# A change to a kernel

A Trainium2 kernel in Tile. Each change is traced through the code before it is run; then its result is given, and at the end why.

## The inputs

From the reference program:

~~~python
D_MODEL = 2048
BATCH = 1
SEQ = 512
DEPTH = 1
HEAD_DIM = 128
N_HEADS_A = 8
N_HEADS_B = 8
D_A = N_HEADS_A * HEAD_DIM
D_B = N_HEADS_B * HEAD_DIM
D_MIX = D_A + D_B
Q_RANK = 512
IDX_HEADS = 16
IDX_DIM = 64
TOPK_MAX = 256
N_BUCKETS = 32
MAX_DISTANCE = 128
Q_BLOCK = 128
N_GROUPS = 4
EXPERTS_PER_GROUP = 8
N_EXPERTS = N_GROUPS * EXPERTS_PER_GROUP
EXPERT_TOPK = 2
D_EXPERT = 512
MOE_BLOCK = 128
N_MOD = 6
EPS = 1e-6
IN_COLS = (Q_RANK, HEAD_DIM, HEAD_DIM, IDX_DIM, IDX_HEADS, D_B, D_B, D_B)
D_IN = sum(IN_COLS)
kernel_name = "hymba_dsa_stickbreak_hmoe_layer"
_drawn_inputs = setup_inputs
def setup_inputs(seed: int = 0) -> dict:
    key = jax.random.key(seed)
    ks = jax.random.split(key, 24)
    f = jnp.float32
    nrm = lambda k, shape, s: jax.random.normal(k, shape, f) * s
    L, D = DEPTH, D_MODEL
    return {
        "x": nrm(ks[0], (BATCH, SEQ, D), 1.0),
        "c": nrm(ks[1], (BATCH, D), 1.0),
        "w_mod": nrm(ks[2], (L, D, N_MOD * D), 0.5 * D ** -0.5),
        "b_mod": nrm(ks[3], (L, N_MOD * D), 0.02),
        "ln1_g": 1.0 + nrm(ks[4], (L, D), 0.02),
        "w_in": nrm(ks[5], (L, D, D_IN), D ** -0.5),
        "q_norm_g": 1.0 + nrm(ks[6], (L, Q_RANK), 0.02),
        "w_q_up": nrm(ks[7], (L, Q_RANK, D_A + IDX_HEADS * IDX_DIM), Q_RANK ** -0.5),
        "q_gain": 1.0 + nrm(ks[8], (L, HEAD_DIM), 0.02),
        "k_gain": 1.0 + nrm(ks[9], (L, HEAD_DIM), 0.02),
        "rel_bias": nrm(ks[10], (N_BUCKETS, N_HEADS_A), 0.5),
        "gn_a": 1.0 + nrm(ks[11], (L, D_A), 0.02),
        "gn_b": 1.0 + nrm(ks[12], (L, D_B), 0.02),
        "w_out": nrm(ks[13], (L, D_MIX, D), D_MIX ** -0.5),
        "ln2_g": 1.0 + nrm(ks[14], (L, D), 0.02),
        "router_g": nrm(ks[15], (L, D, N_GROUPS), D ** -0.5),
        "router_e": nrm(ks[16], (L, D, N_EXPERTS), D ** -0.5),
        "w_gate": nrm(ks[17], (L, N_EXPERTS, D, D_EXPERT), D ** -0.5),
        "w_up": nrm(ks[18], (L, N_EXPERTS, D, D_EXPERT), D ** -0.5),
        "w_down": nrm(ks[19], (L, N_EXPERTS, D_EXPERT, D), D_EXPERT ** -0.5),
    }
def setup_inputs(seed=0):
    import zlib
    import numpy as np
    out = dict(_drawn_inputs(seed))
    spreads = {}
    factors = {'ln1_g': 4.006,
     'q_norm_g': 4.74,
     'q_gain': 8.0,
     'k_gain': 8.0,
     'gn_a': 8.0,
     'gn_b': 7.873,
     'ln2_g': 4.507}
    for name, (base, spread) in spreads.items():
        noise = np.random.default_rng([zlib.crc32(name.encode()), seed]).standard_normal(out[name].shape)
        drawn = base * np.exp(spread * noise) if base else spread * noise
        out[name] = __import__('jax').numpy.asarray(drawn.astype(out[name].dtype))
    for name, factor in factors.items():
        out[name] = (out[name] * factor).astype(out[name].dtype)
    return out
~~~

## The kernel

This version passes the check below. Parts that the changes do not touch are left out, as marked.

~~~python
import math
from contextlib import ExitStack
import numpy as np
import concourse.bass as bass
import concourse.tile as tile
from concourse import mybir
from concourse.bass import ds
from concourse._compat import with_exitstack
F32 = mybir.dt.float32
F32R = mybir.dt.float32r
BF = mybir.dt.bfloat16
I32 = mybir.dt.int32
AF = mybir.ActivationFunctionType
OP = mybir.AluOpType
AX = mybir.AxisListType
PSUM = bass.MemoryType.PSUM
P = 128
S = 512
D = 2048
HD = 128
NA = 848
NE = 32
EPS = 1e-6
NEG = -1e30
SEL = -3e38
CAP = 64
# ... lines 27 to 34 stand in the diff
RATES = (1.2, 1.4, 1.1, 1.5, 0.6, 0.95, 0.2, 0.8, 0.65)
# ... lines 36 to 42 stand in the diff
    def __init__(self, n):
        self.q, self.owed, self.k = [[] for _ in range(n)], 0.0, 0
    def add(self, lane, *gs):
        self.q[lane] += gs
    def tick(self, n=1.0):
        self.owed += n * len(self.q)
        while self.owed >= 1:
            self.owed -= 1
            q = self.q[self.k]
            self.k = (self.k + 1) % len(self.q)
            if q and next(q[0], StopIteration) is StopIteration:
# ... lines 54 to 60 left out
def tile_hybrid_layer(ctx: ExitStack, tc, A, out, dbg=None):
    nc = tc.nc
    x, xT, w_mod, w_in, w_q_up, rel_bias, w_out = (
        A[k] for k in ("x", "xT", "w_mod", "w_in", "w_q_up", "rel_bias", "w_out"))
    w_gate, w_up, w_down = A["w_gate"], A["w_up"], A["w_down"]
    sm = ctx.enter_context(tc.tile_pool(name="sm", bufs=1))
    big = ctx.enter_context(tc.tile_pool(name="big", bufs=23))
    ps = ctx.enter_context(tc.tile_pool(name="ps", bufs=4, space=PSUM))
    ctx.enter_context(tc.manual_schedule())
    def slot(shape, dt=F32, name="b"):
        t = big.tile(shape, dt, name=name, tag="b")
        return t
    def bank(tag, name, dt=F32):
        t = ps.tile([P, 512], dt, name=name, tag=tag)
        return t
    V, G, T, SC, Q = nc.vector, nc.gpsimd, nc.tensor, nc.scalar, nc.sync
    def act(o, i, f=AF.Copy, **kw):
        return SC.activation(o, i, f, **kw)
    def mm(o, l, r, start, stop, skip=False):
        return T.matmul(o, l, r, start=start, stop=stop, skip_group_check=skip)
    def debug(name, ap):
        if dbg is not None and name in dbg:
            G.dma_start(dbg[name], ap)
    def k2(shape, name, dt=F32):
        t = sm.tile(shape, dt, name=name, tag="k2", bufs=4)
        return t
    vecs = sm.tile([P, NV], F32, name="vecs")
    cst = sm.tile([P, NC_], F32, name="cst")
    ohd = k2([32, 384], "ohd")
    relb = sm.tile([32, 8], F32, name="relb")
    Q.dma_start(vecs, A["vecs"])
    xt = []
    def load_x(c):
        t = slot([P, 4, S], name=f"xt{c}")
# ... lines 95 to 97 left out
    G.dma_start(cst, A["cst"])
    G.dma_start(ohd, A["ohd"])
    G.dma_start(relb, rel_bias)
    ident = cst[:, C_ID:C_ID + 128]
# ... lines 102 to 105 left out
    ones, mones = (t.to_broadcast([P, P]) for t in (one1, mone1))
# ... lines 107 to 109 left out
    cmask = cst[:, C_CM:C_CM + 128]
    ustrict = cst[:, C_US:C_US + 128]
# ... lines 112 to 116 left out
    V.tensor_scalar(sil, sil, 1.0, None, op0=OP.add)
    V.reciprocal(sil, sil)
    V.tensor_tensor(sil, sil, vecs[:, V_C:V_C + 16], op=OP.mult)
    def rstd(o, i, n):
        act(o, i, AF.Ln, scale=1.0 / n, bias=eps)
        act(o, o, AF.Exp, scale=-0.5)
        t = sm.tile(list(o.shape), F32, name="rt", tag="tmp", bufs=3)
        V.scalar_tensor_tensor(t, i, n * EPS, o, op0=OP.add, op1=OP.mult)
        V.scalar_tensor_tensor(t, t, 1.0 / n, o, op0=OP.mult, op1=OP.mult)
        V.tensor_scalar(t, t, -0.5, 1.5, op0=OP.mult, op1=OP.add)
        V.tensor_tensor(o, o, t, op=OP.mult)
# ... lines 128 to 138 left out
    def src(it):
        k = it[0]
        if k == "m":
            _, v, c, q = it
            if c is None:
                return w_mod_v[:, q, v * D:v * D + D], [P, D]
            o, n, r = PIECES[c]
            return w_mod_v[:, r * q:r * q + r, v * D + o:v * D + o + n], [P, r, n]
        if k == "A":
            _, c, h = it
            return w_in_v[c][:, h, :, 0:NA], [P, 2, NA]
        if k == "B":
            _, n, c = it
# ... lines 152 to 154 left out
        if k == "O":
            _, c, q = it
# ... lines 157 to 161 left out
        if it[1] >= NE - 2:
            return w_dc_v[it[1]][..., 512 * it[2]:512 * it[2] + 512], [P, 4, 512]
        return w_d_v[it[1], it[2]], [P, D]
    PIECES = tuple((256 * d, 256, 8) for d in range(8))
    items = []
    def halves(w):
        return [w] if w[0] == "A" else [w + (0,), w + (1,)]
    for d, (o, n, r) in enumerate(PIECES):
        mod = [("m", v, d, q) for v in (SH1, SC1) for q in range(16 // r)]
        es = [(o // 512, o % 512 // 256 + e) for e in range(n // 256)]
        wa, wb = ([k + e for e in es] for k in (("A",), ("B", 2)))
# ... lines 173 to 177 left out
    def spread(ws, n):
        ws = [p for w in ws for p in halves(w)]
        for k, w in enumerate(ws):
            items.append(w)
            for _ in range(n * (k + 1) // len(ws) - n * k // len(ws)):
# ... lines 183 to 185 left out
    work.update({f"O{k}": [("O", c, q) for q in range(a, b)] for k, (c, a, b) in enumerate(OSEG)})
# ... lines 187 to 189 left out
    n_phase1 = len(items)
    for n in range(NE // 2):
        items += [(k, 2 * n + r, c) for k in "gud" for c in range(4) for r in range(2)]
    raw, begun, n_loaded = {}, set(), 0
    def load_to(n):
        nonlocal n_loaded
        while n_loaded < min(n, len(items)):
            it = items[n_loaded]
            n_loaded += 1
            if it[0] in "BQO":
                it = it[:-1]
                if it in begun:
                    continue
                begun.add(it)
            ap, shape = src(it)
            t = slot(shape, name="w_" + "_".join(map(str, it)))
            if it[0] == "B":
                for e in range(2):
                    Q.dma_start(t[:, e], ap[:, e])
            else:
                Q.dma_start(t, ap)
            raw[it] = t
# ... lines 212 to 220 left out
    def gemv(acc, w, s, cut, first):
        lo, hi = slice(0, cut), slice(cut, acc.shape[-1])
        if first:
            V.tensor_scalar(acc[:, lo], w[:, lo], s, None, op0=OP.mult)
            act(acc[:, hi], w[:, hi], AF.Identity, scale=s)
        else:
            V.scalar_tensor_tensor(acc[:, lo], w[:, lo], s, acc[:, lo], op0=OP.mult, op1=OP.add)
            act(w[:, hi], w[:, hi], AF.Identity, scale=s)
            G.tensor_tensor(acc[:, hi], acc[:, hi], w[:, hi], op=OP.add)
    def mod_chunk(v, c, q, lag):
        w = raw.pop(("m", v, c, q))
        if c is None:
            if q == 0:
                accs[v] = slot([P, D], name=f"accv{v}")
                if v in (G1, G2):
                    G.memset(accs[v], 0.0)
                    G.dma_start(accs[v][0:1], A["b_gate"][int(v == G2):int(v == G2) + 1])
# ... lines 238 to 243 left out
        if q == 0:
            accs[v, c] = k2([P, n], f"acc{v}{c}") if v == SH1 and c else bank("at", f"md{v}{c}")
        acc = accs[v, c]
        for i in range(r):
            s = sil[:, r * q + i:r * q + i + 1]
            if v == SC1 or c == 0:
                k = 32 * (i % 4)
                mm(acc[k:k + 32, :n], s.to_broadcast([P, 32]), w[:, i], q == 0 and i < 4, r * q + i >= 12, True)
            else:
                gemv(acc, w[:, i], s, n * SHARE // 16, q == 0 and i == 0)
    def first_cols(c):
        o, n, _ = PIECES[c]
        return n // 256, slice(o // 128, (o + n) // 128)
    def turned(v, c):
        pb = accs.pop((v, c))
        e, k = first_cols(c)
        row = sm.tile([P, 256 * e], F32, name="row", tag="tmp", bufs=3)
        act(row, pb[:, :256 * e])
        yield
        for m in range(e):
            for j in range(2):
                T.transpose(pb[:, 256 * m + 128 * j:256 * m + 128 * j + 128],
                            row[:, 256 * m:256 * m + 256].rearrange("r (p j) -> r j p", j=2)[:, j], ident)
        dst, bo = ((sh1, V_SH1), (a1, V_SC1))[v == SC1]
        V.tensor_reduce(dst[:, k], pb[:, :256 * e].rearrange("p (j i r) -> p j r i", i=4, r=32)[:, :, 0], axis=AX.X, op=OP.add)
        V.tensor_tensor(dst[:, k], dst[:, k], vecs[:, bo + k.start:bo + k.stop], op=OP.add)
        if v == SC1:
            V.scalar_tensor_tensor(a1[:, k], a1[:, k], 1.0, vecs[:, V_LN1 + k.start:V_LN1 + k.stop],
                                   op0=OP.add, op1=OP.mult)
    def sh1_done(c):
        pb, acc = bank("at", f"sh1{c}"), accs.pop((SH1, c))
        e, k = first_cols(c)
        l = acc.rearrange("p (m q j) -> p m j q", m=e, j=2)
        for m in range(e):
            for j in range(2):
                for q in range(4):
                    qs = slice(32 * q, 32 * q + 32)
                    mm(pb[qs, 2 * m + j:2 * m + j + 1], l[:, m, j, qs], one1, True, True)
        V.tensor_tensor(sh1[:, k], pb[:, :2 * e], vecs[:, V_SH1 + k.start:V_SH1 + k.stop], op=OP.add)
    def mod_done(v, c, acc):
        pb = bank("at", f"md{v}{c}")
        if v in (G1, G2):
            mm(pb, ones, acc, True, True)
            act(acc, pb)
            rowv[v] = accs[v]
            return
        l = acc.rearrange("p (q j) -> p j q", j=4)
        for j in range(4):
            for q in range(4):
                qs = slice(32 * q, 32 * q + 32)
                mm(pb[qs, j:j + 1], l[:, j, qs], one1, True, True)
        cs = slice(4 * c, 4 * c + 4)
        bo, dst = {SC2: (V_SC2, a2), SH2: (V_SH2, sh2)}[v]
        V.tensor_tensor(dst[:, cs], pb[:, :4], vecs[:, bo + 4 * c:bo + 4 * c + 4], op=OP.add)
        if v == SC2:
            V.scalar_tensor_tensor(dst[:, cs], dst[:, cs], 1.0, vecs[:, V_LN2 + 4 * c:V_LN2 + 4 * c + 4],
                                   op0=OP.add, op1=OP.mult)
    hH, hL = [], []
    def split(src_t, shape, name):
        h, l = slot(shape, F32R, name=name + "H"), slot(shape, F32R, name=name + "L")
        act(h, src_t)
        V.tensor_tensor(l, src_t, h.bitcast(F32), op=OP.subtract)
        return h, l
    def make_h(c, j):
        if j == 0:
            hH.append(slot([P, 4, S], F32R, name=f"h{c}H"))
            hL.append(slot([P, 4, S], F32R, name=f"h{c}L"))
# ... lines 311 to 319 left out
    def w_chunk(it):
        if it[0] == "A":
# ... lines 322 to 325 left out
        t = slot([P, 2, 2, 512], F32R, name="hl")
# ... lines 327 to 332 left out
    def advance(it, lag):
        nonlocal n_done
        target = it if isinstance(it, int) else items.index(it)
        while n_done <= target:
            load_to(n_done + 1 + AHEAD)
# ... lines 338 to 343 left out
        load_to(n_done + AHEAD)
    rb = sm.tile([P, S], F32, name="rb", tag="rb", bufs=2)
    pss = bank("at", "xss")
# ... lines 347 to 349 left out
    load_to(6)
    for c in range(4):
        sq = slot([P, 4, S], name=f"xsq{c}")
        act(sq, xt[c], AF.Square)
        sr = sm.tile([P, S], F32, name="sqr", tag="tmp", bufs=3)
        V.tensor_reduce(sr, sq.rearrange("p j t -> p t j"), axis=AX.X, op=OP.add)
        mm(pss, ones, sr, c == 0, c == 3)
    rstd(rb, pss, D)
    def times_rb(c, js, eng):
        for j in js:
            eng.tensor_tensor(xt[c][:, j], xt[c][:, j], rb, op=OP.mult)
    times_rb(0, range(2), V)
    for c in (2, 3):
        times_rb(c, range(4), G)
    pb = bank("at", "b31")
    mm(pb[:8, :384], relb, ohd, True, True)
    brow = k2([8, 384], "brow")
# ... lines 367 to 369 left out
    V.tensor_copy(identb, ident)
    V.tensor_scalar(smaskb, ustrict, -NEG, NEG, op0=OP.mult, op1=OP.add)
    V.tensor_scalar(negU, ustrict, -1.0, None, op0=OP.add)
    dram = ctx.enter_context(tc.tile_pool(name="dram", bufs=1, space=bass.MemoryType.DRAM))
    bd = dram.tile([8, 384], F32, name="bd")
    G.dma_start(bd, brow)
    tb = []
    def make_tb():
        hank = slot([P, 8, 256], name="hank")
        G.dma_start(hank, bass.AP(tensor=bd.tensor, offset=bd.offset, ap=[[1, P], [384, 8], [1, 256]]))
# ... lines 380 to 404 left out
    def piece(d):
        o, n, _ = PIECES[d]
# ... lines 407 to 409 left out
        A, B = ({e: HL.pop(k + (e,)) for e in es} for k in (("A", c), ("B", 2, c)))
        first, last = d == 0, d == len(PIECES) - 1
# ... lines 412 to 423 left out
        pb = bank("at", "ka")
# ... lines 425 to 477 left out
    for _ in prepare(0):
# ... lines 479 to 483 left out
        for _ in piece(d):
            next(nxt, None)
        for _ in nxt:
# ... lines 487 to 492 left out
    def chain_a():
        pc = bank("at", "cqss")
# ... lines 495 to 522 left out
        V.scalar_tensor_tensor(kp, kp, kq, rk, op0=OP.mult, op1=OP.mult)
# ... lines 524 to 537 left out
    def main_b(n, c, h):
        wH, wL = HL.pop(("B", n, c, h))
        if c == 0 and h == 0:
            mbanks["b"] = [bank("mm", f"B{n}{i}") for i in range(4)]
        pm = mbanks["b"]
        for i in range(4):
            for jj in range(2):
                j = 2 * h + jj
                first, last = c == 0 and j == 0, c == 3 and j == 3
                a, b = hH[c][:, j], hL[c][:, j]
                s = slice(128 * i, 128 * i + 128)
                if n < 4:
                    mm(pm[i], wH[:, jj, s], a, first, False)
                    mm(pm[i], wH[:, jj, s], b, False, False)
                    mm(pm[i], wL[:, jj, s], a, False, last)
                else:
                    mm(pm[i], a[:, s], wH[:, jj], first, False)
                    mm(pm[i], a[:, s], wL[:, jj], False, False)
                    mm(pm[i], b[:, s], wH[:, jj], False, last)
            if c == 3 and h == 1:
                lst = (qb, kb, vb)[n // 2]
                if i == 0:
                    lst[n % 2] = slot([P, 4, S], name=f"B{n}")
# ... lines 561 to 567 left out
    def main_q(n, h):
        wH, wL = HL.pop(("Q", n, h))
        if h == 0:
            mbanks["b"] = [bank("mm", f"Q{n}{i}") for i in range(4)]
        pm = mbanks["b"]
        for i in range(4):
            for jj in range(2):
                j = 2 * h + jj
                a, b = cqH[0][:, j], cqL[0][:, j]
                s = slice(128 * i, 128 * i + 128)
# ... lines 578 to 580 left out
            if h == 1:
                lst = qi if n >= 2 else qa
                if i == 0:
                    lst[n % 2] = slot([P, 4, S], name=f"Q{n}")
# ... lines 585 to 588 left out
    def q_norm(n):
        pq = bank("at", "qss")
        for i in range(4):
            sq = sm.tile([P, S], F32, name="qsq", tag="tmp", bufs=3)
# ... lines 593 to 602 left out
    def index(i):
        W = 128 * (i + 1)
        sel[i] = acc = k2([P, W], f"sel{i}")
        G.memset(acc[:, :W - 128], 0.0)
        G.tensor_copy(acc[:, W - 128:], cmask)
        for hh in range(16):
            pb = bank("at", "ix")
            r = slice(64 * (hh % 2), 64 * (hh % 2) + 64)
            mm(pb[:, :W], qi[hh // 8][r, (hh // 2) % 4, 128 * i:128 * i + 128], kidx[r, :W], True, True)
            yield
            rt = sm.tile([P, S], F32, name="rt", tag="tmp", bufs=3)
            act(rt[:, :W], pb[:, :W], AF.Relu, scale=absw[:, i, hh:hh + 1])
            V.scalar_tensor_tensor(acc, rt[:, :W], sgnw[:, i, hh:hh + 1], acc, op0=OP.mult, op1=OP.add)
        debug(f"score{i}", acc)
        indexed[i] = True
        yield
    def topk(i):
# ... lines 620 to 622 left out
        acc = sel[i]
        for r in range(16):
            m8 = sm.tile([P, 8], F32, name="m8", tag="m8", bufs=2)
            V.max(out=m8, in_=acc)
            V.match_replace(out=acc, in_to_replace=m8, in_values=acc, imm_value=SEL)
            yield
        V.tensor_scalar(acc, acc, SEL, NEG, op0=OP.not_equal, op1=OP.mult)
        selected[i] = True
        yield
    def dsa(i, hp):
        W = 128 * (i + 1)
        ts = slice(128 * i, 128 * i + 128)
# ... lines 635 to 637 left out
        both = slot([P, 2, 2, S], name="lg")
        lg, pT = both[:, 0], both[:, 1].rearrange("p a b -> p (a b)").rearrange("p (b n) -> p b n", b=4)
        nm = sm.tile([P, 6], F32, name="nm", tag="nm", bufs=2)
        mk = cmask if i == 0 else sel[i]
        for hh in range(2):
            pb = bank("at", "lgp")
            mm(pb[:, :W], qa[g][:, h0 + hh, ts], kp[:, :W], True, True)
            yield
            V.scalar_tensor_tensor(lg[:, hh, :W], pb[:, :W], rq[:, g, h0 + hh, i:i + 1], mk,
                                   op0=OP.mult, op1=OP.add)
# ... lines 648 to 651 left out
        V.reduce_max(out=nm[:, 0:2], in_=lg[:, :, :W], axis=AX.X, negate=True)
        yield
        for hh in range(2):
            act(lg[:, hh, :W], lg[:, hh, :W], AF.Exp, bias=nm[:, hh:hh + 1], accum_out=nm[:, 2 + hh:3 + hh])
# ... lines 656 to 660 left out
        for b in range(0, i + 1, 2):
            n = min(2, i + 1 - b)
            pb = bank("at", "pTp")
            for k in range(n):
                for hh in range(2):
                    T.transpose(pb[:, 256 * k + 128 * hh:256 * k + 128 * hh + 128],
                                lg[:, hh, 128 * (b + k):128 * (b + k) + 128], ident)
# ... lines 668 to 670 left out
        po = bank("at", "po")
        for b in range(i + 1):
            mm(po[:, :256], nat[:, b, 0:128], pT[:, b], b == 0, b == i)
        yield
        act(qa[g][:, h0:h0 + 2, ts], po[:, :256].rearrange("p (h t) -> p h t", h=2))
# ... lines 676 to 678 left out
    pk = [slice(o, o + 512 - 128 * j) for j, o in enumerate((0, 512, 896, 1152))]
    todo, weighed = list(range(8)), []
    def stick(h):
# ... lines 682 to 684 left out
        buf = slot([P, 1664], name="st")
        tot = buf[:, 1152:1664]
        for js in ((2, 3), (1,), (0,)):
            o = pk[js[0]].start
            at = {j: slice(pk[j].start - o, pk[j].stop - o) for j in js}
            n = at[js[-1]].stop
            z = bank("at", "z")[:, :n]
            for j in js:
                zj = z[:, at[j]]
# ... lines 694 to 703 left out
            if js == (2, 3):
                mm(z[:, 128:256], mones, e[:, 256:384], False, False, True)
                G.tensor_tensor(tot[:, 384:], e[:, 128:256], e[:, 256:384], op=OP.add)
            else:
                mm(z[:, 128:], mones, tot[:, 128 * js[0] + 128:], False, False, True)
            for j in js:
                mm(z[:, at[j]], negU, e[:, at[j]], False, j == js[-1], True)
            if js == (1,):
                G.tensor_tensor(tot[:, 256:], tot[:, 256:], e[:, 128:], op=OP.add)
            if js[0]:
                G.tensor_copy(tot[:, 128 * js[0]:128 * js[0] + 128], e[:, 0:128])
# ... lines 715 to 718 left out
    def stick_pv(h, buf):
        g, hh = divmod(h, 4)
        po = bank("at", "pob")
        for j in (3, 2, 1, 0):
            mm(po[:, 128 * j:], vb[g][:, j, 128 * hh:128 * hh + 128], buf[:, pk[j]], j == 3, j == 0, True)
        yield
        act(qb[g][:, hh], po)
        if ssb[g] is None:
            ssb[g] = k2([P, S], f"ssb{g}")
            act(ssb[g], po, AF.Square)
        else:
            t = sm.tile([P, S], F32, name="sqt", tag="tmp", bufs=3)
            act(t, po, AF.Square)
            G.tensor_tensor(ssb[g], ssb[g], t, op=OP.add)
# ... lines 733 to 738 left out
    def sticks(left=0):
        while stick_left[0] > left:
            if weighed and vb_done[weighed[0][0] // 4]:
                yield from stick_pv(*weighed.pop(0))
            elif len(todo) > left and opened[0] < room() and kb_done[todo[0] // 4] and qb_done[todo[0] // 4]:
                yield from stick(todo.pop(0))
# ... lines 745 to 748 left out
    def norm_o(n, o, gn):
        while (dsa_left, stick_left)[n][0]:
            yield
        if n == 0:
            ss = [k2([P, S], "ssa")]
            act(ss[0], o[0][:, 0], AF.Square)
            for h in range(1, 8):
                sq = sm.tile([P, S], F32, name="osq", tag="tmp", bufs=3)
                act(sq, o[h // 4][:, h % 4], AF.Square)
                G.tensor_tensor(ss[0], ss[0], sq, op=OP.add)
# ... lines 759 to 763 left out
        pb = bank("at", f"on{n}")
        for g, sq in enumerate(ss):
            mm(pb, ones, sq, g == 0, g == len(ss) - 1)
        r = sm.tile([P, S], F32, name=f"ro{n}", tag="rb", bufs=2)
# ... lines 768 to 770 left out
        for g in range(2):
            while not h_left[0] <= 2:
                yield
            h, l = (slot([P, 4, S], F32R, name=f"o{n}{g}{z}") for z in "HL")
            for hh in range(5):
                if hh < 4:
                    k = gn + 4 * g + hh
                    V.scalar_tensor_tensor(o[g][:, hh], o[g][:, hh], vecs[:, k:k + 1], r, op0=OP.mult, op1=OP.mult)
# ... lines 779 to 792 left out
    def steps(name, rate):
        for it in (it for it in main if it[0] + str(it[1]) == name):
# ... lines 795 to 798 left out
            for _ in (main_b if it[0] == "B" else main_q)(*it[1:]):
# ... lines 800 to 810 left out
    low_eng[0] = G
# ... lines 812 to 824 left out
    x1 = []
    ssx = sm.tile([P, 4, 4], F32, name="ssx")
    Rs = slot([P, 2, 16, 36], name="router")
    R0, R3 = Rs[:, 0], Rs[:, 1]
    G.dma_start(R0, A["router"].rearrange("p (j n) -> p j n", j=16))
    rowb = sm.tile([P, 36], F32, name="rowb")
    rt = [None]
    def router_b():
        pb = bank("at", "rowb")
        for j in range(16):
            mm(pb[:, :36], sh2[:, j:j + 1].to_broadcast([P, P]), R0[:, j], j == 0, j == 15)
        V.tensor_copy(rowb, pb[:, :36])
    def router_w():
        V.tensor_tensor(R3, R0, a2[:, :, None].to_broadcast([P, 16, 36]), op=OP.mult)
        rt[0] = bank("at", "router")
    def main_o(c, q, h, start, stop):
        wH, wL = HL.pop(("O", c, q, h))
        if start:
            mbanks["b"] = [bank("mm", f"O{c}{i}") for i in range(4)]
        if q == 0 and h == 0:
            xc = slot([P, 4, 512], name=f"x1_{c}")
            Q.dma_start(xc, x_v[:, :, 512 * c:512 * c + 512])
            x1.append(xc)
        pm = mbanks["b"]
        oH, oL = oS[q // 2, q % 2]
        for t in range(4):
            ts = slice(128 * t, 128 * t + 128)
            for jj in range(2):
                j = 2 * h + jj
                first, last = start and jj == 0, stop and jj == 1
                mm(pm[t], oH[:, j, ts], wH[:, jj], first, False)
                mm(pm[t], oH[:, j, ts], wL[:, jj], False, False)
                mm(pm[t], oL[:, j, ts], wH[:, jj], False, last)
            if (c, q, h) == (3, 3, 1):
                add_up(c, t, pm, V)
                if t:
                    turn(c, t - 1)
                if t > 1:
                    route(c, t - 2)
            yield
        if stop:
            if c == 3:
                turn(c, 3)
                route(c, 2)
# ... lines 869 to 880 stand in the diff
    def add_up(c, t, pm, eng):
# ... lines 882 to 887 stand in the diff
            T.transpose(pt[:, 128 * j:128 * j + 128], x1[c][:, t].rearrange("p (k j) -> p j k", j=4)[:, j], ident)
        x1T[t] = sm.tile([P, S], F32, name="x1T", tag="rb", bufs=2)
        act(x1T[t], pt)
        jk = sm.tile([P, S], F32, name="jk", tag="tmp", bufs=3)
        act(jk, x1[c][:, t], AF.Square, accum_out=ssx[:, t, c:c + 1])
    def route(c, t):
        for j in range(4):
            mm(rt[0][:, 36 * t:36 * t + 36], x1T[t][:, 128 * j:128 * j + 128], R3[:, 4 * c + j],
               c == 0 and t == 0 and j == 0, c == 3 and t == 3 and j == 3, True)
    def resid(c):
# ... lines 898 to 907 left out
        debug(f"x1_{c}", x1[c])
    seg_of = {("O", c, q, h): k for k, (c, a, b) in enumerate(OSEG) for q in range(a, b) for h in range(2)}
# ... lines 910 to 912 left out
    for k, it in enumerate(main_os):
        if it == ("O", 0, 2, 0):
            lanes.until(lambda: (1, 1) in oS)
        if k == len(main_os) - 1:
            advance(n_phase1 - 1, 1)
            lanes.drain()
        advance(main_os[min(k + 1, len(main_os) - 1)], LAG)
        for _ in main_o(*it[1:], it in starts, it in ends):
            lanes.tick(RATES[5 + min(seg_of[it], 3)])
        if k < len(main_os) - 1:
            later_run()
    lanes.drain()
    load_to(n_phase1 + 15)
    def st(shape, name):
        return sm.tile(shape, F32, name=name)
    lgt = k2([P, 4, 36], "lgt")
    V.tensor_tensor(lgt, rt[0][:, :144].rearrange("p (t e) -> p t e", t=4), r2[:, :, None].to_broadcast([P, 4, 36]),
                    op=OP.mult)
    V.tensor_tensor(lgt, lgt, rowb[:, None, :].to_broadcast([P, 4, 36]), op=OP.add)
    debug("lgt", lgt)
    gl, le = lgt[:, :, 0:4], lgt[:, :, 4:36].rearrange("p t (g e) -> p t g e", g=4)
    scratch, used = k2([P, 512], "scratch"), [0]
    def part(shape):
        n, o = math.prod(shape[1:]), used[0]
        used[0] += n
        v = scratch[:, o:o + n]
        return v if len(shape) == 2 else v.rearrange("p (a b) -> p a b", a=shape[1])
    def bc(v, n):
        return v[:, :, None].to_broadcast([P, 4, n])
    def exps(o, i, m, n, name):
        z = part([P, 4])
        V.tensor_tensor(o, i, bc(m, n), op=OP.subtract)
        act(o, o, AF.Exp)
        V.tensor_reduce(z, o, axis=AX.X, op=OP.add)
        V.reciprocal(z, z)
        return z
    def first_max(oh, m, i, order, n, name):
        V.reduce_max(out=m, in_=i, axis=AX.X)
        V.tensor_tensor(oh, i, bc(m, n), op=OP.is_equal)
        V.tensor_tensor(oh, oh, order[:, None, :].to_broadcast([P, 4, n]), op=OP.mult)
# ... lines 953 to 967 stand in the diff
    tmp = sm.tile([P, 4, 4, 8], F32, name="lsel", tag="tmp", bufs=3)
    V.tensor_tensor(tmp, le, ohg[:, :, :, None].to_broadcast([P, 4, 4, 8]), op=OP.mult)
    l8, p8 = part([P, 4, 8]), part([P, 4, 8])
    V.tensor_reduce(l8, tmp.rearrange("p t g e -> p t e g"), axis=AX.X, op=OP.add)
    oh1, oh2, m1, m2 = part([P, 4, 8]), part([P, 4, 8]), part([P, 4]), part([P, 4])
    first_max(oh1, m1, l8, d8, 8, "fm1")
    V.scalar_tensor_tensor(p8, oh1, NEG, l8, op0=OP.mult, op1=OP.add)
    first_max(oh2, m2, p8, d8, 8, "fm2")
    M = k2([P, 3, 4, 32], "M")
    for i, oh in enumerate((oh1, oh2)):
        V.tensor_tensor(M[:, i].rearrange("p t (g e) -> p t g e", g=4),
                        ohg[:, :, :, None].to_broadcast([P, 4, 4, 8]),
                        oh[:, :, None, :].to_broadcast([P, 4, 4, 8]), op=OP.mult)
    V.tensor_tensor(M[:, 2], M[:, 0], M[:, 1], op=OP.add)
    pp = bank("at", "pos")
    mm(pp[:, :128], ustrict, M[:, 2].rearrange("p t e -> p (t e)"), True, False, True)
    for u in range(4):
        mm(pp[:, 32 * u + 32:160], ones, M[:, 2, u:u + 1].to_broadcast([P, 4 - u, 32]), False, u == 3, True)
    while deferred:
        later_run()
    posE = sm.tile([P, 4, 32], F32, name="posE", tag="tmp", bufs=3)
    V.tensor_tensor(posE, pp[:, :128].rearrange("p (t e) -> p t e", t=4),
                    cst[:, None, C_EI:C_EI + 32].to_broadcast([P, 4, 32]), op=OP.add)
    key = st([P, 2, 4], "key")
    for i in range(2):
# ... lines 993 to 1002 stand in the diff
    V.tensor_reduce(p2, p8, axis=AX.X, op=OP.add)
    V.tensor_tensor(p2, p2, z8, op=OP.mult)
    den = part([P, 4])
    V.tensor_tensor(den, z8, p2, op=OP.add)
    V.reciprocal(den, den)
    V.tensor_tensor(den, den, zg, op=OP.mult)
    V.tensor_tensor(gt[:, 0], z8, den, op=OP.mult)
# ... lines 1010 to 1072 stand in the diff
    base = n_phase1
    def need(i, k, e, c):
        load_to(base + i + 1 + AH)
        return raw.pop((k, e, c))
# ... lines 1077 to 1087 stand in the diff
        for f in range(4):
            T.transpose(pt[:, 128 * f:128 * f + 128], u[:, 128 * f:128 * f + 128], ident)
        uT = k2([P, S], "uT")
        act(uT, pt)
        return uT
    def down(py, uT, f, ws):
# ... lines 1094 to 1161 stand in the diff
    for b in range(1, 4):
        V.scalar_tensor_tensor(nbk, cnt, float(CAP + 128 * b), nbk, op0=OP.is_gt, op1=OP.add)
    tot = st([P, 1], "tot")
    toti = sm.tile([P, 1], I32, name="toti")
    V.tensor_reduce(tot, nbk, axis=AX.X, op=OP.add)
    V.tensor_copy(toti, tot)
    reg = nc.values_load(toti[0:1, 0:1], min_val=0, max_val=16,
                         skip_runtime_bounds_check_because="1024 assignments fill under 16 such blocks")
# ... lines 1170 to 1178 stand in the diff
        for i in range(5):
            k, a, b = 1 << i, end[:, i % 2], end[:, (i + 1) % 2]
            V.tensor_copy(b[:, :k], a[:, :k])
            V.tensor_tensor(b[:, k:], a[:, k:], a[:, :32 - k], op=OP.add)
        end = end[:, 1]
        num = ov[:, 257:258]
        V.memset(num, 0.0)
        with tc.For_i(0, reg, 1):
            oc = ov[:, 264:272]
            ei = sm.tile([P, 1], I32, name="ei")
            V.tensor_scalar(j32, end, num, None, op0=OP.is_le)
            V.tensor_reduce(oc[:, 0:1], j32, axis=AX.X, op=OP.add)
            V.tensor_copy(ei, oc[:, 0:1])
            V.tensor_scalar(oc[:, 1:2], oc[:, 0:1], 512.0, None, op0=OP.mult)
            V.tensor_scalar(ohe, cst[:, C_EI:C_EI + 32], oc[:, 1:2], None, op0=OP.is_equal)
            V.tensor_tensor(j32, end, nbk, op=OP.subtract)
            V.tensor_tensor(j32, j32, ohe, op=OP.mult)
            V.tensor_reduce(oc[:, 2:3], j32, axis=AX.X, op=OP.add)
            V.tensor_tensor(oc[:, 3:4], num, oc[:, 2:3], op=OP.subtract)
            V.tensor_scalar(oc[:, 3:4], oc[:, 3:4], 128.0, float(CAP), op0=OP.mult, op1=OP.add)
            V.tensor_tensor(oc[:, 3:4], oc[:, 3:4], oc[:, 1:2], op=OP.add)
# ... lines 1200 to 1209 stand in the diff
                    w = slot([P, 4, 512], name="wo")
# ... lines 1211 to 1230 stand in the diff
_CST = None
def _constants():
    p = np.arange(128)
    cst = np.zeros((128, NC_), np.float32)
    cst[:, C_ID:C_ID + 128] = np.eye(128)
# ... lines 1236 to 1242 stand in the diff
    cst[:, C_D4:C_D4 + 4] = np.arange(4, 0, -1)[None, :]
    flip = (p[:, None] + p[None, :] == 127).astype(np.float32)
    d = 255 - np.arange(384)
    dd = np.maximum(d, 1).astype(np.float32)
    large = 16 + (np.log(dd / np.float32(16)) / np.float32(math.log(8)) * 16).astype(np.int32)
    b = np.where(d < 16, d, np.minimum(large, 31))
    ohd = ((b[None, :] == np.arange(32)[:, None]) & (d >= 0)[None, :]).astype(np.float32)
    return cst, ohd, flip
def _prepare(inputs):
    f = lambda n: np.asarray(inputs[n])
    fold = lambda v: v.reshape(4, 128, 4, -1).transpose(1, 0, 2, 3).reshape(128, -1)
    fold8 = lambda v: v.reshape(8, 128, 2).transpose(1, 0, 2).reshape(128, -1)
    tall = lambda v: v.reshape(-1, 128).T
    bm = f("b_mod").reshape(6, 2048)
    vecs = np.concatenate(
        [fold8(bm[1]), fold8(bm[0]), fold(bm[4]), fold(bm[3]), fold8(f("ln1_g")), fold(f("ln2_g")),
         f("c").reshape(128, 16), tall(f("q_norm_g")), tall(f("q_gain")), tall(f("k_gain")), tall(f("gn_a")),
         tall(f("gn_b"))], axis=1)
    cst, ohd, flip = _constants()
    a = {
        "x": f("x").reshape(512, 2048), "xT": f("x").reshape(512, 2048).T, "w_mod": f("w_mod")[0],
# ... lines 1264 to 1269 stand in the diff
    import concourse.bacc as bacc
    from concourse.bass_utils import run_bass_kernel_spmd
    arrays = _prepare(inputs)
    nc = bacc.Bacc("TRN2", target_bir_lowering=False, num_devices=1)
    aps = {n: nc.dram_tensor(f"in_{n}", a.shape, mybir.dt.from_np(a.dtype), kind="ExternalInput").ap()
           for n, a in arrays.items()}
    o = nc.dram_tensor("out_0_dram", (512, 2048), F32, kind="ExternalOutput").ap()
    with tile.TileContext(nc) as tc:
        tile_hybrid_layer(tc, aps, o)
    r = run_bass_kernel_spmd(nc, [{f"in_{n}": a for n, a in arrays.items()}], core_ids=[0])
    return r.results[0]["out_0_dram"].reshape(1, 512, 2048)
~~~

## The check

Each version is built for the chip and then run in the instruction-level simulator with its race detector on. The run must end, and the outputs must be finite and agree with the reference within bounds. A version can fail by a data race, a semaphore race, a deadlock, NaN or inf, wrong values, a read of memory that it has not written, or a refusal by the build. The simulator fills memory that was never written with NaN and refuses most reads of bytes that still belong to an earlier tile. Tile gives a tile its slot at its first write; tiles of one tag take their slots in the order in which the code first writes them, while other ready work may be reordered; a deadlock over slots is found when the kernel is built.

## Change 1, to the kernel above

~~~diff
--- before.py
+++ after.py
@@ -27,8 +27,9 @@
 V_SC1, V_SH1, V_SC2, V_SH2, V_LN1, V_LN2, V_C = (16 * i for i in range(7))
 V_QN, V_QG, V_KG, V_GA, V_GB = 112, 116, 117, 118, 126
 NV = 134
-C_ID, C_US, C_CM, C_IO, C_SK, C_EI, C_D8, C_D4 = 0, 128, 256, 384, 512, 528, 560, 568
-NC_ = 572
+C_ID, C_US, C_CM, C_SK, C_EI, C_D8, C_D4 = 0, 128, 256, 384, 400, 432, 440
+NC_ = 444
+AWAY = 4096
 ORDER = ("B0", "B4", "Q2", "Q3", "Q0", "Q1", "B1", "B3", "B5")
 SEGS = ("B0 B4 Q2 Q3", "Q0 Q1 B1", "B3", "B5", "O0 O1", "O2 O3 O4 O5")
 MODS = (5, 7, 4, 11, 4, 30)
@@ -36,7 +37,6 @@
 ROOM = (3, 3, 4)
 PRE = 3
 FAR = ("B0",)
-GATH = (6, 2)
 SHARE = 6
 CUT = (1280, 1280, 1536, 768)
 class Lanes:
@@ -869,12 +869,14 @@
                 route(c, 3)
                 V.tensor_reduce(rs, ssx, axis=AX.X, op=OP.add)
                 rstd(r2, rs, D)
+                keep(c)
             while len(deferred) > (2 if c == 3 else 0):
                 later_run()
             if c < 3:
                 for t in range(4):
                     add_up(c, t, pm, G)
                 if q == 3:
+                    keep(c)
                     lanes.add(0, resid(c))
     r2, rs = (sm.tile([P, 4], F32, name=n) for n in ("r2", "rs"))
     x1T = {}
@@ -882,6 +884,9 @@
         tmp = sm.tile([P, S], F32, name="mix", tag="tmp", bufs=3)
         V.tensor_tensor(tmp, pm[t], rowv[G1][:, 512 * c:512 * c + 512], op=OP.mult)
         eng.tensor_tensor(x1[c][:, t], x1[c][:, t], tmp, op=OP.add)
+    x1d = dram.tile([S, D], F32, name="x1d")
+    def keep(c):
+        G.dma_start(x1d.rearrange("(t p) d -> p t d", p=P)[:, :, 512 * c:512 * c + 512], x1[c])
     def turn(c, t):
         pt = bank("at", "x1t")
         for j in range(4):
@@ -953,15 +958,7 @@
         w = part([P, 4])
         V.reduce_max(out=w, in_=oh, axis=AX.X)
         V.tensor_tensor(oh, oh, bc(w, n), op=OP.is_equal)
-    iota, slotk = cst[:, C_IO:C_IO + 128], cst[:, C_SK:C_SK + 16]
-    def prep(kbase, iota=iota):
-        oh_t = sm.tile([P, 4, P], F32, name="oht", tag="tmp", bufs=3)
-        V.scalar_tensor_tensor(oh_, iota[:, None, :].to_broadcast([P, 4, P]), kbase,
-                               bc(key[:, 0], P), op0=OP.add, op1=OP.is_equal)
-        V.scalar_tensor_tensor(oh_t, iota[:, None, :].to_broadcast([P, 4, P]), kbase,
-                               bc(key[:, 1], P), op0=OP.add, op1=OP.is_equal)
-        V.tensor_tensor(oh_, oh_, oh_t, op=OP.add)
-        V.tensor_tensor(oh_, oh_, bc(r2, P), op=OP.mult)
+    slotk = cst[:, C_SK:C_SK + 16]
     pg, ohg, mg = part([P, 4, 4]), part([P, 4, 4]), part([P, 4])
     d4, d8 = cst[:, C_D4:C_D4 + 4], cst[:, C_D8:C_D8 + 8]
     first_max(ohg, mg, gl, d4, 4, "fmg")
@@ -993,10 +990,20 @@
         kt = sm.tile([P, 4, 32], F32, name="kt", tag="tmp", bufs=3)
         V.tensor_tensor(kt, M[:, i], posE, op=OP.mult)
         V.tensor_reduce(key[:, i], kt, axis=AX.X, op=OP.add)
-    oh_ = k2([P, 4, P], "ohp")
-    prep(0.0)
     cnt = st([P, 32], "cnt")
     V.tensor_copy(cnt, pp[:, 128:160])
+    rows = slot([P, 4, S], name="rows")
+    more = slot([P, 2, S], name="more")
+    rrow, toki = more[:, 0], more[:, 1]
+    G.dma_start(toki, A["toki"])
+    def make_row(dst, col):
+        pb = bank("at", "rows")
+        for t in range(4):
+            mm(pb[:, 128 * t:128 * t + 128], col[:, t:t + 1].to_broadcast([P, P]), ident, True, True)
+        act(dst, pb)
+    make_row(rows[:, 0], key[:, 0])
+    make_row(rows[:, 1], key[:, 1])
+    make_row(rrow, r2)
     zg, gt = exps(pg, gl, mg, 4, "zg"), st([P, 2, 4], "gt")
     z8, p2 = exps(p8, l8, m1, 8, "z8"), part([P, 4])
     V.tensor_tensor(p8, p8, oh2, op=OP.mult)
@@ -1010,63 +1017,66 @@
     V.tensor_tensor(gt[:, 1], p2, den, op=OP.mult)
     debug("key", key)
     debug("gt", gt)
-    rows = slot([P, 4, S], name="rows")
-    def make_rows():
-        for i, col in enumerate((key[:, 0], key[:, 1], gt[:, 0], gt[:, 1])):
-            pb = bank("at", "rows")
-            for t in range(4):
-                mm(pb[:, 128 * t:128 * t + 128], col[:, t:t + 1].to_broadcast([P, P]), ident, True, True)
-            act(rows[:, i], pb)
-    def prep_t(sk):
+    xg = [slot([P, D], name=f"xg{i}") for i in range(2)]
+    for t in xg:
+        G.memset(t, 0.0)
+    def find(sk, xs):
         oT = k2([P, S], "oT", F32R)
-        g = sm.tile([P, 4], F32, name="gs", tag="gs", bufs=2)
+        g = sm.tile([P, 6], F32, name="gs", tag="gs", bufs=3)
+        gi = sm.tile([P, 1], I32, name="gi", tag="gi", bufs=3)
         t1 = sm.tile([P, S], F32, name="t1", tag="tmp", bufs=3)
         V.tensor_scalar(t1, rows[:, 0], sk, None, op0=OP.is_equal)
         V.scalar_tensor_tensor(oT, rows[:, 1], sk, t1, op0=OP.is_equal, op1=OP.add)
+        t2 = sm.tile([P, S], F32, name="t2", tag="tmp", bufs=3)
+        V.scalar_tensor_tensor(t2, oT.bitcast(F32), 1.0, toki, op0=OP.mult, op1=OP.mult, accum_out=g[:, 0:1])
+        V.tensor_scalar(g[:, 1:2], g[:, 0:1], float(AWAY), None, op0=OP.add)
+        V.tensor_copy(gi, g[:, 1:2])
+        G.indirect_dma_start(xs, None, x1d[:, :], bass.IndirectOffsetOnAxis(ap=gi[:, 0:1], axis=0),
+                             bounds_check=S - 1, oob_is_err=False)
+        t3 = sm.tile([P, S], F32, name="t3", tag="tmp", bufs=3)
+        V.scalar_tensor_tensor(t3, oT.bitcast(F32), 1.0, rrow, op0=OP.mult, op1=OP.mult, accum_out=g[:, 2:3])
+        return oT, g
+    def gates(sk, g):
         for i in range(2):
             t2 = sm.tile([P, S], F32, name="t2", tag="tmp", bufs=3)
             V.scalar_tensor_tensor(t2, rows[:, i], sk, rows[:, 2 + i], op0=OP.is_equal, op1=OP.mult,
-                                   accum_out=g[:, i:i + 1])
-        V.tensor_tensor(g[:, 2:3], g[:, 0:1], g[:, 1:2], op=OP.add)
-        return oT, g[:, 2:3]
-    def gather(xe, c):
+                                   accum_out=g[:, 3 + i:4 + i])
+        V.tensor_tensor(g[:, 5:6], g[:, 3:4], g[:, 4:5], op=OP.add)
+        return g[:, 5:6]
+    def normed(xs, g, cs=slice(0, D)):
+        V.tensor_scalar(xs[:, cs], xs[:, cs], g[:, 2:3], None, op0=OP.mult)
+    def turn_x(xe, xs, c):
         pb = bank("at", "ga")
-        for t in range(4):
-            for j in range(4):
-                mm(pb[:, 128 * j:128 * j + 128], x1[c][:, t].rearrange("p (k j) -> p j k", j=4)[:, j], oh_[:, t],
-                   t == 0 and j == 0, t == 3 and j == 3, True)
-            yield
+        for j in range(4):
+            T.transpose(pb[:, 128 * j:128 * j + 128],
+                        xs[:, 512 * c:512 * c + 512].rearrange("p (k j) -> p j k", j=4)[:, j], ident)
         for j in range(4):
             k = 4 * c + j
             act(xe[:, k], pb[:, 128 * j:128 * j + 128], AF.Identity, bias=sh2[:, k:k + 1], scale=a2[:, k:k + 1])
-    acc = [None] * 4
-    state = {"first": True}
+    acc = x1
     def gated(y, g, yH, yL, q):
         cs = slice(512 * q, 512 * q + 512)
         yt = sm.tile([P, S], F32, name="yt", tag="tmp", bufs=3)
         V.scalar_tensor_tensor(yt, y, g, rowv[G2][:, cs], op0=OP.mult, op1=OP.mult)
         act(yH[:, cs], yt)
         V.tensor_tensor(yL[:, cs], yt, yH[:, cs].bitcast(F32), op=OP.subtract)
-    def combine(oT, yH, yL, q, t, first):
-        pb = bank("at", "cb")
+    def combine(oT, yH, yL, q, t, tag="at"):
+        pb = bank(tag, "cb")
         cs = slice(512 * q, 512 * q + 512)
         ts = slice(128 * t, 128 * t + 128)
         mm(pb, oT[:, ts], yH[:, cs], True, False)
         mm(pb, oT[:, ts], yL[:, cs], False, True)
-        V.tensor_tensor(acc[q][:, t], pb, (x1 if first else acc)[q][:, t], op=OP.add)
-    def gather_pair(n):
-        xe = slot([P, 16, P], name="xe")
-        yield xe
-        for c in range(4):
-            yield from gather(xe, c)
-    def finish_pair(n, oT, yH, yL):
-        if n == 0:
-            for q in range(4):
-                acc[q] = slot([P, 4, 512], name=f"acc{q}")
+        return lambda: V.tensor_tensor(acc[q][:, t], pb, acc[q][:, t], op=OP.add)
+    def add_pair(oT, yH, yL):
+        for q in range(4):
+            for f in [combine(oT, yH, yL, q, t, "mm") for t in range(4)]:
+                f()
+            yield
+    def last_pair(oT, yH, yL):
         for q in range(4):
             for t in range(4):
-                combine(oT, yH, yL, q, t, n == 0)
-                if n == NE // 2 - 1 and t % 2:
+                combine(oT, yH, yL, q, t)()
+                if t % 2:
                     Q.dma_start(out_v[:, t - 1:t + 1, 512 * q:512 * q + 512], acc[q][:, t - 1:t + 1])
                 yield
     AH = 9
@@ -1077,11 +1087,13 @@
     def flat(g):
         for _ in g:
             pass
-    def hidden(pgu):
+    def gate_fn(pb):
         sg = sm.tile([P, S], F32, name="sg", tag="rb", bufs=2)
-        act(sg, pgu[0], AF.Silu)
+        act(sg, pb, AF.Silu)
+        return sg
+    def hidden(sg, pb):
         u = sm.tile([P, S], F32, name="u", tag="rb", bufs=2)
-        V.tensor_tensor(u, sg, pgu[1], op=OP.mult)
+        V.tensor_tensor(u, sg, pb, op=OP.mult)
         return u
     def hidden_t(u):
         pt = bank("at", "uT")
@@ -1094,68 +1106,70 @@
         for r in range(2):
             hs = slice(64 * r, 64 * r + 64)
             mm(py[hs], uT[:, 128 * f + 64 * r:128 * f + 64 * r + 64], ws[r], f == 0, f == 3, True)
-    gp = gather_pair(0)
-    xe = next(gp)
+    xe = slot([P, 16, P], name="xe")
+    oT, g = find(slotk[:, 0:1], xg[0])
+    make_row(rows[:, 2], gt[:, 0])
+    make_row(rows[:, 3], gt[:, 1])
+    for c in range(4):
+        normed(xg[0], g, slice(512 * c, 512 * c + 512))
+        turn_x(xe, xg[0], c)
     done = iter(())
-    for n in range(NE // 2):
+    NP = NE // 2
+    for n in range(NP):
         pgu = []
         i = 24 * n
+        last = n == NP - 1
         for k in "gu":
-            if k == "u" and n + 1 < NE // 2:
-                prep(1024.0 * (n + 1))
             po = bank("at", k)
             pgu.append(po)
+            if k == "g":
+                gate = gates(slotk[:, n:n + 1], g)
+                if not last:
+                    after = find(slotk[:, n + 1:n + 2], xg[(n + 1) % 2])
             for c in range(4):
                 ws = [need(i + r, k, 2 * n + r, c) for r in range(2)]
                 i += 2
-                if n == 0 and k == "g":
-                    for _ in range(5 if c == 0 else 4):
-                        next(gp, None)
-                if n == 0 and k == "u" and c == 1:
-                    make_rows()
                 for j in range(4):
                     for r in range(2):
                         hs = slice(64 * r, 64 * r + 64)
                         mm(po[hs], xe[:, 4 * c + j, hs], ws[r][:, j], c == 0 and j == 0, c == 3 and j == 3, True)
-                    if j % 2:
-                        next(done, None)
+                if (k, c) in (("g", 2), ("u", 1)):
+                    next(done, None)
+            if k == "g":
+                sg = gate_fn(po)
+        u = hidden(sg, pgu[1])
+        next(done, None)
+        uT = hidden_t(u)
+        next(done, None)
         flat(done)
-        u = hidden(pgu)
-        gp = iter(())
-        if n + 1 < NE // 2:
-            gp = gather_pair(n + 1)
-            xe = next(gp)
-        for _ in range(GATH[0]):
-            next(gp, None)
-        uT = hidden_t(u)
-        for _ in range(GATH[1]):
-            next(gp, None)
-        oT, g = prep_t(slotk[:, n:n + 1])
+        if not last:
+            normed(xg[(n + 1) % 2], after[1])
+            xe = slot([P, 16, P], name="xe")
         py = [bank("mm", f"y{q}") for q in range(4)]
-        last = n == NE // 2 - 1
         if last:
             yH, yL = slot([P, D], F32R, name="yH"), slot([P, D], F32R, name="yL")
-            done = finish_pair(n, oT, yH, yL)
+            done = last_pair(oT, yH, yL)
         for f in range(4):
             ws = [need(i + r, "d", 2 * n + r, f) for r in range(2)]
             i += 2
             if last:
                 for k in range(4):
                     down(py[f], uT, k, [w[:, k] for w in ws])
-                gated(py[f], g, yH, yL, f)
+                gated(py[f], gate, yH, yL, f)
                 for _ in range(4 if f else 0):
                     next(done)
                 continue
             for q in range(4):
                 down(py[q], uT, f, [w[:, 512 * q:512 * q + 512] for w in ws])
-                next(gp, None)
+                if q % 2 and f < 2:
+                    turn_x(xe, xg[(n + 1) % 2], 2 * f + q // 2)
         if last:
             break
-        flat(gp)
         yH, yL = slot([P, D], F32R, name="yH"), slot([P, D], F32R, name="yL")
         for q in range(4):
-            gated(py[q], g, yH, yL, q)
-        done = finish_pair(n, oT, yH, yL)
+            gated(py[q], gate, yH, yL, q)
+        done = add_pair(oT, yH, yL)
+        oT, g = after
     flat(done)
     nbk = st([P, 32], "nbk")
     V.tensor_scalar(nbk, cnt, float(CAP), None, op0=OP.is_gt)
@@ -1170,9 +1184,7 @@
     with tc.If(reg > 0):
         ov = k2([P, 512], "ov")
         end = ov[:, 0:64].rearrange("p (i e) -> p i e", i=2)
-        j32, ohe, ip, pc = ov[:, 64:96], ov[:, 96:128], ov[:, 128:256], ov[:, 256:257]
-        V.tensor_copy(ip[:, 0:64], iota[:, 0:64])
-        V.tensor_scalar(ip[:, 64:], iota[:, 0:64], 64.0, None, op0=OP.add)
+        j32, ohe, pc = ov[:, 64:96], ov[:, 96:128], ov[:, 256:257]
         V.tensor_scalar(pc, slotk[:, 0:1], 512.0, -448.0, op0=OP.is_ge, op1=OP.mult)
         V.tensor_tensor(pc, pc, slotk[:, 0:1], op=OP.add)
         V.tensor_copy(end[:, 0], nbk)
@@ -1200,10 +1212,12 @@
             V.tensor_tensor(oc[:, 4:5], oc[:, 3:4], pc, op=OP.add)
             er = nc.values_load(ei[0:1, 0:1], engines=[mybir.EngineType.SP], min_val=0, max_val=NE - 1,
                                 skip_runtime_bounds_check_because="a count of experts that end before a block")
-            prep(oc[:, 3:4], ip)
+            oT, g = find(oc[:, 4:5], xg[0])
+            g = (g, gates(oc[:, 4:5], g))
+            normed(xg[0], g[0])
             xo = slot([P, 16, P], name="xo")
             for c in range(4):
-                flat(gather(xo, c))
+                turn_x(xo, xg[0], c)
             pgu = [bank("at", f"go{i}") for i in range(2)]
             for pk, wv in zip(pgu, (w_g_v, w_u_v)):
                 for c in range(4):
@@ -1211,20 +1225,19 @@
                     Q.dma_start(w, wv[ds(er, 1), c].rearrange("a p j f -> p (a j) f"))
                     for j in range(4):
                         mm(pk, xo[:, 4 * c + j], w[:, j], c == 0 and j == 0, c == 3 and j == 3)
-            uT = hidden_t(hidden(pgu))
+            uT = hidden_t(hidden(gate_fn(pgu[0]), pgu[1]))
             py = [bank("mm", f"yo{i}") for i in range(4)]
             for f in range(4):
                 w = slot([P, D], name="wo")
                 Q.dma_start(w, w_d_v[ds(er, 1), f].rearrange("a p d -> p (a d)"))
                 for q in range(4):
                     mm(py[q], uT[:, 128 * f:128 * f + 128], w[:, 512 * q:512 * q + 512], f == 0, f == 3)
-            oT, g = prep_t(oc[:, 4:5])
             yH, yL = slot([P, D], F32R, name="yH"), slot([P, D], F32R, name="yL")
             for q in range(4):
-                gated(py[q], g, yH, yL, q)
+                gated(py[q], g[1], yH, yL, q)
             for q in range(4):
                 for t in range(4):
-                    combine(oT, yH, yL, q, t, False)
+                    combine(oT, yH, yL, q, t)()
             V.tensor_scalar(num, num, 1.0, None, op0=OP.add)
         for q in range(4):
             Q.dma_start(out_v[:, :, 512 * q:512 * q + 512], acc[q])
@@ -1236,7 +1249,6 @@
     cst[:, C_CM:C_CM + 128] = np.where(p[None, :] > p[:, None], NEG, 0.0)
     cst[:, C_US:C_US + 128] = (p[:, None] < p[None, :])
     key = (p // 64) * 512 + p % 64
-    cst[:, C_IO:C_IO + 128] = key[None, :]
     cst[:, C_SK:C_SK + 16] = key[:, None] + 1024 * np.arange(16)[None, :]
     cst[:, C_EI:C_EI + 32] = 512 * np.arange(32)[None, :]
     cst[:, C_D8:C_D8 + 8] = np.arange(8, 0, -1)[None, :]
@@ -1264,6 +1276,7 @@
         "w_in": f("w_in")[0], "w_q_up": f("w_q_up")[0], "rel_bias": f("rel_bias"),
         "w_out": f("w_out")[0], "w_gate": f("w_gate")[0], "w_up": f("w_up")[0], "w_down": f("w_down")[0],
         "router": fold(np.concatenate([f("router_g")[0], f("router_e")[0]], axis=1)), "vecs": vecs, "b_gate": bm[[2, 5]], "cst": cst, "ohd": ohd, "flip": flip,
+        "toki": np.tile(np.arange(512, dtype=np.float32) - AWAY, (128, 1)),
     }
     return {k: np.ascontiguousarray(v) for k, v in a.items()}
 def kernel(**inputs):
~~~

### Trace

**Step 1. The hunks in order.**
- Constants: `C_IO` goes, later offsets shift by 128, `NC_` = 444, `AWAY` = 4096. `GATH` goes.
- `main_o`: `keep(c)` is added for c = 3 after `rstd`, and for c < 3 at q == 3.
- `x1d`: a DRAM tile [512, 2048], with `keep` storing `x1[c]` by a gpsimd DMA.
- `iota`, `prep` and the k2 tile `oh_` go.
- Before the gates: slots `rows` and `more`, a DMA of `toki`, `make_row` in bank "at".
- `xg`: two slots of tag "b", memset on gpsimd. `find` uses an indirect DMA. `gates`, `normed` and `turn_x` are new. `acc = x1`.
- `hidden` is split. The pair loop is rewritten with `xe`, `after`, `add_pair` and `last_pair`.
- The overflow block uses `find`, `gates` and `turn_x`.
- Host: the `C_IO` fill goes, and `toki` is added.

**Step 2. Constant offsets.** ID is 0, US 128, CM 256, SK 384 (16 wide), EI 400 (32), D8 432 (8), D4 440 (4), ending at 444 = `NC_`. The fills use the names. No printed `C_IO` use remains.

**Step 3. Are the bytes of `x1d` complete before the gather?** For c < 3, `add_up(c, t, pm, G)` runs over all t, then `keep(c)` at q == 3, the last q of that column. For c = 3 the `add_up` calls are inside the t loop, before the `if stop` block. Columns 512c to 512c+511 for c = 0..3 cover 2048. Row t*128+p holds `x1[c][p, t]`, matching "(t p) d". `def keep` stands after `main_o` but before the driving loop calls it, and `dram` exists earlier. The lines of `resid` are left out; whether it alters `x1` is not visible. `x1d` is a pool tile, so the gather depends on the stores through the tracked accesses. Closed on the printed lines.

**Step 4. Index arithmetic.** `toki` = token − 4096. A matched slot sums to token − 4096, plus 4096 gives the token. An unmatched slot gives 0 + 4096, beyond `bounds_check` 511, with `oob_is_err=False`, so the row stays as it was: zero from the memset, or an older finite row. Such a row has `g[:, 2:3]` = 0, so `normed` zeroes it. All values are small integers, exact in fp32. The memset makes every row of `xg` finite before the first gather; NaN times 0 would not be 0.

**Step 5. Can all the tag "b" slots be had?** `big` has `bufs=23`, and `slot` puts everything under tag "b". The passing line `load_to(n_phase1 + 15)` stands after `lanes.drain()` and before `lgt`. The items after `n_phase1` are `(k, 2 * n + r, c) for k in "gud" for c in range(4) for r in range(2)`: none is a B, Q or O item, so each makes its own slot. By that line, 15 weight tiles have been first written: eight g pieces and seven u pieces of pair 0.

Live at that point in the new code:
- `x1`: 4 slots, held to the end, because `acc = x1` and the final stores read them.
- `rowv[G2]`, which is `accs[G2]` from `slot([P, D], ...)`: 1, read by `gated`.
- weights: 15.

That makes 20. `Rs`, `rowv[G1]` and the `oS` tiles have their last printed uses before this and are taken as freed.

**Step 6. The next first writes, in code order.** `make_row(rows[:, 0], ...)` and the DMA of `toki` take `rows` and `more`: 22 in use. Then `for t in xg: G.memset(t, 0.0)` takes `xg[0]`: 23 in use. `xg[1]` wants a 24th. `xe`, first written by the `act` in `turn_x`, wants a 25th.

**Step 7. Could anything give a slot back before `xg[1]` needs it?**
- `rows` is read by every `find` and `gates`, the overflow block included. `more` holds `rrow` and `toki`, read by every `find`.
- `xg[0]` is read and refilled for each even pair, and again in the overflow block.
- `x1` and `rowv[G2]` last through the pairs.
- A weight is released only after its matmuls. The first is `mm(po[hs], xe[:, 4 * c + j, hs], ws[r][:, j], ...)` for g, c = 0. It reads `xe`.

`xe` is the same tag and is first written after `xg[1]` in the code, so it cannot take a slot ahead of `xg[1]`. Thus `xg[1]` waits for a weight, the weight for `xe`, and `xe` for `xg[1]`. The cycle is closed.

**Step 8. Is the count sensitive to an unseen item?** Leaving `rowv[G2]` out altogether, 4 + 15 + `rows` + `more` + two `xg` = 23, and `xe` is the 24th: still a cycle. Unseen live tiles would only add to the count. Could the DMAs of the last weights be issued later than `xg`? First writes of one tag follow code order, and those DMAs come earlier in it. `need` starts with `load_to(base + 0 + 1 + 9)`, which is 10, below the 15 already loaded, so it neither adds nor relieves.

**Step 9. Cross-check with the passing code.** There, 4 + 1 + 15 = 20, and only `xe` is taken before the first weight matmul: 21. `rows` comes at k = "u", c = 1, after eight or more weights have been taken. It fits with two spare slots, in line with the count. The change takes four more tiles before the first matmul.

**Step 10. The steady state, briefly.** In a middle pair: `x1` 4, G2 1, `rows`, `more`, two `xg`, one `xe`, `yH` and `yL` 2, making 12, plus about 10 weights: 22. With a second `xe` at the turnover it is at most 23, and the older one frees after the u matmuls. The trouble is at the head only.

**Step 11. The other places.** k2 has 4 slots: `oT` of three pairs plus `uT` makes 4, and `scratch` and `M` have been used up by then. The transposes in `turn_x` go to one bank, read afterwards by scalar. `add_pair` takes four "mm" banks, freed by its own adds before `py` is taken, and `flat(done)` precedes `py`. The gather is issued from gpsimd, which the Trainium skill's "DMA: Bandwidth & Descriptors" names for indirect transfers. None of these yields an earlier failure.

**Step 12. Weighing.** One fault was found, certain on every schedule: 15 preloaded weights plus the tiles that must exist before the first expert matmul need 25 slots of 23. It would be met when the kernel is built, as a deadlock over slots. The forecast is a deadlock.

Verdict before the run: it deadlocks (chance of passing: 5 in 100).

### Result

The version deadlocked.

~~~text
DeadlockException: Deadlock detected!
Tile xg1_6486 (needed by I-6488, InstMemset from kernel.py::1022) is waiting for a slot of tag 'b' of pool 'big' (bufs=23); all of that tag's slots are held by accv5_5690, more_6448, rows_6447, w_g_0_0_6231, w_g_0_1_6265, w_g_0_2_6375, w_g_0_3_6379, w_g_1_0_6260, w_g_1_1_6373, w_g_1_2_6377, w_g_1_3_6381, w_u_0_0_6383, w_u_0_1_6387, w_u_0_2_6391, w_u_0_3_6395, w_u_1_0_6385, w_u_1_1_6389, w_u_1_2_6393, x1_0_4792, x1_1_5004, x1_2_5541, x1_3_5961, xg0_6485.
If the tiles on a line above must be live at the same time, raise bufs= for their tag or give some of them another tag.
  line 1290, in kernel: with tile.TileContext(nc) as tc:
~~~

## Trying a fix

Steps 5 to 7 found this: xg1 waits on 23 held slots, among them 15 weights, accv5, four x1 tiles, rows, more and xg0. Ten non-weight tiles must coexist, so `load_to(n_phase1 + 15)` may preload at most 13; the first two `need` calls ask for 11.

~~~diff
--- before.py
+++ after.py
@@ -928,5 +928,5 @@
             later_run()
     lanes.drain()
-    load_to(n_phase1 + 15)
+    load_to(n_phase1 + 12)
     def st(shape, name):
         return sm.tile(shape, F32, name=name)
~~~

Twelve weights, four x1 tiles, accv5, rows, more, two xg tiles and xe make 22 of 23, so the first expert matmul can run and free weights. Later, the old yH and yL with 11 weights reach exactly 23, without a cycle, because those weights can be consumed. The remaining risk is a fault hidden behind the deadlock, in the indirect gather or the overflow block. Chance of passing: 77 in 100.

The patched version passed the check.

The run confirms that preloading 12 weights removes the deadlock; the patched version was not run on a chip. It cures the fault: with 22 of 23 slots in use, the first expert matmul can run. It gives up three weight tiles of preload and keeps the whole change. A preload of 13 would fill the pool exactly by the same count, but no run tested it. Giving `xg` a tag of its own would also break the cycle by that count, but with `big` kept at 23 slots it needs 16 KiB more of SBUF per partition, and no run showed that this space is there.

## Why change 1 failed

The check's description gives the rule: a tile takes its slot at its first write, in code order within a tag. So every tile of the tag that is first written before the first consumer of the preload and is still live when it runs, the consumer's own `xe` included, must fit beside the whole preload.

Before the change these lines were protected because only `xe` came between the preload and the first weight matmul, and `rows` was written in pair 0's "u" loop, after weights had been used.

On a chip. The build stops while the instructions are being ordered, so no program exists and nothing reaches a chip.

The trace in hindsight. The trace reached the real cause, and steps 5 to 7 decided it. Step 12's total of 25 slots recounts as 4 + 1 + 15 + 4 + 1.

Step 5 took `Rs`, `rowv[G1]` and the `oS` tiles as freed. The holder list contains none of them, which settles that doubt. Step 3 left `resid` open because its lines are left out; the patched version passes with those lines as they stand.

Step 10's "about 10 weights" is a little low: the second `need` of a step loads up to 11 outstanding, so a middle pair reaches 23 before the second `xe`. That `xe` comes after `flat(done)`, when `yH` and `yL` can be released, so the conclusion holds. The passing run agrees with steps 10 and 11 that the later code hides no second fault for the check.

To carry over. When a change moves or adds tiles of a shared tag ahead of the first consumer of preloaded tiles, or keeps such tiles live for longer, count against `bufs` the preload, the long-lived tiles and the tiles first written up to that consumer, leaving out those that can be released without it. Check too whether the consumer itself waits for a tile of the same tag.
